# A change to a kernel

A Trainium2 kernel in raw Bass. Each change is traced through the code before it is run; then its result is given, and at the end why.

## The inputs

From the reference program:

~~~python
D_MODEL = 1024
BATCH = 1
SEQ = 1024
DEPTH = 1
GLA_HEADS = 4
GLA_KEY_DIM = D_MODEL // 2
GLA_VALUE_DIM = D_MODEL
GLA_HEAD_K = GLA_KEY_DIM // GLA_HEADS
GLA_HEAD_V = GLA_VALUE_DIM // GLA_HEADS
GATE_RANK = 16
GATE_NORMALIZER = 16.0
CHUNK = 64
POOL_GROUPS = 4
POOL_WIDTH = D_MODEL // 2
POOL_GROUP_W = POOL_WIDTH // POOL_GROUPS
POOL_OUT_GROUP_W = D_MODEL // POOL_GROUPS
POOL_WINDOWS = (2, 4, 8, 16)
N_BRANCHES = 2
D_FF = -(-8 * D_MODEL // (3 * 256)) * 256
IN_WIDTH = 2 * GLA_KEY_DIM + 2 * GLA_VALUE_DIM + 2 * GATE_RANK + POOL_WIDTH + N_BRANCHES * D_MODEL
EPS = 1e-6
ML_HEADS = 4
ML_QK = 64
ML_V = 128
ML_CONV = 4
ML_CHUNK = 64
MLA_HEADS = 8
MLA_NOPE = 64
MLA_ROPE = 32
MLA_V = 64
MLA_Q_RANK = 256
MLA_KV_RANK = 128
ROPE_THETA = 10000.0
Q_BLOCK = 128
D_FF_2 = 4 * D_MODEL
ML_WIDTH = ML_HEADS * ML_V
MLA_WIDTH = MLA_HEADS * MLA_V
MIX_WIDTH = ML_WIDTH + MLA_WIDTH
QK_COLS = 2 * ML_HEADS * ML_QK
GATE_COLS = 2 * ML_HEADS
_drawn_inputs = setup_inputs
def setup_inputs(seed=0):
    out = dict(first_inputs(seed))
    for name, value in second_inputs(seed + 1).items():
        if name != "x":
            out[name + "_2"] = value
    return out
def setup_inputs(seed=0):
    import zlib
    import numpy as np
    out = dict(_drawn_inputs(seed))
    spreads = {}
    factors = {'b_decay_fwd': 3.6,
     'b_decay_bwd': 3.493,
     'conv_b_2': 23.009,
     'q_norm_2': 6.955,
     'kv_norm_2': 4.3,
     'ml_head_norm_2': 8.0}
    for name, (base, spread) in spreads.items():
        noise = np.random.default_rng([zlib.crc32(name.encode()), seed]).standard_normal(out[name].shape)
        drawn = base * np.exp(spread * noise) if base else spread * noise
        out[name] = jnp.asarray(drawn.astype(out[name].dtype))
    for name, factor in factors.items():
        out[name] = (out[name] * factor).astype(out[name].dtype)
    return out
~~~

## The kernel

This version passes the check below. Parts that the changes do not touch are left out, as marked.

~~~python
import itertools
from contextlib import ExitStack
import concourse.bass as bass
from concourse import mybir
ALU = mybir.AluOpType
ACT = mybir.ActivationFunctionType
AX = mybir.AxisListType
F32 = mybir.dt.float32
F32R = mybir.dt.float32r
I32 = mybir.dt.int32
BF16 = mybir.dt.bfloat16
P = 128
D = 1024
T = 1024
KT = D // P
# ... lines 16 to 34 left out
N_IN = 45
U_YA = U_IN + N_IN
U_WO = U_YA + KT
U_IN2 = U_WO + KT
N_IN2 = 17
U_QKV = U_IN2 + N_IN2
# ... lines 41 to 51 left out
THREE = {U_IN2 + 4} | {U_QKV + 2 * h for h in range(0, 8, 2)}
# ... lines 53 to 68 left out
P2 = P1O + 4 * len(HALF1)
CH2 = F2 // 8
P2O = P2 + 4 * CH2
N_PAIR = P2O + 4 * CH2
P1_LAST, P2_LAST = P2 - 1, N_PAIR - 1
# ... lines 74 to 114 left out
def nth(u):
    return u // 2 + 1
class Step:
    def __init__(self, c, s=0, i=0):
        self.c, self.s, self.i = c, s, i
    def __add__(self, k):
        return Step(self.c + k, self.s, self.i)
    def times(self, m, plus=0):
        v = self.c * m + plus
        return self.i * (self.s * m) + v if self.s else v
    @property
    def par(self):
        return self.c % 2
    def nth(self, plus=0):
        v = self.c // 2 + 1 + plus
        return self.i * (self.s // 2) + v if self.s else v
    def landed(self):
        return self.i * (8 * self.s) + LANDED[self.c] if self.s else LANDED[self.c]
SEMS = ("p_norm pt_out w_hi w_split unit_done sq_done sq_added norm_sum norm_mean rstd_ready hi_ready lo_ready "
        "consts_ready vec_loaded vec_t xt_tr cols_ready xt_ev x_spilled gla_loaded "
        "qk_loaded v_loaded r_loaded wup_zero z_ready vt_ready sc_ready kdt_ready kv_ready "
        "o_ready o_sum o_stored z_log vtok_ready e_ready sc_fwd kdtok_ready osq_ready r_silu o_rstd o_hi "
        "rmask_ready z_min la_ready b_step dec_ready qk_weighted sc_tile state_step o_norm o_gate "
        "o_lo wpool_loaded u_loaded yb_ready gates_sig merged_hi pool_consts pool_step "
        "pooled_ready merged_lo yb_scaled merged_ready g_again h_times y_made fin_done "
        "mla_loaded latent_hi rope_sin kr_copied vh_tok p_ready mixa_hi ang_step "
        "latent_lo cs_moved lat_loaded side_sq lat_sum lat_mean lat_rstd lat_normed q_copied q_a q_rope rs_inv mixa_lo s_stat "
        "vh_t s_ready pt_ready pv_ready gates_loaded conv_loaded mv_loaded om_loaded "
        "f_log mq_stored  qk_back w_summed num_copied den_ready hsq_sum conv_silu mv_tok om_sig st_exp h_sq h_rstd mixm_hi ml_consts w_ready "
        "m_step g_step conv_step st_w h_step mixm_lo am_t mv_t st_ready ho_ready "
        "y_scaled x_added out_t out_ev x3_turned x3_out").split()
PAIRED = ("x_loaded o_back gab_loaded  r_stored stored unit_out w_landed x_back x1_spilled").split()
LATER = {"sw_sum": ("z_log", 24), "sw_hi": ("e_ready", 32), "sw_lo": ("state_step", 56),
         "s_product": ("kv_ready", 16), "s_first": ("kdtok_ready", 8), "s_post": ("qk_weighted", 32),
         "s_pre": ("b_step", 24), "b_hi": ("vtok_ready", 8), "b_lo": ("la_ready", 8), "t_made": ("dec_ready", 8),
         "t_hi": ("osq_ready", 8), "t_lo": ("z_min", 8), "h_floor": ("o_norm", 16), "h_square": ("gates_sig", 16),
# ... lines 151 to 157 stand in the diff
            ("gla_loaded", 48), ("wpool_loaded", 16))
ROWS_LATER = (("conv_loaded", 16), ("mla_loaded", 32))
ODD_HEADS = (("merged_hi", 8), ("merged_lo", 8))
X1_BACK = (("sc_fwd", 4), ("sc_tile", 4), ("vt_ready", 8), ("o_ready", 8))
N_HID1 = len(PAIRS1)
BEFORE2 = {"b_hi": 12, "b_lo": 12, "t_made": 17, "t_hi": 16, "t_lo": 16, "h_floor": 3 * N_HID1,
           "h_square": 4 * N_HID1, "h_mixed": 4 * N_HID1,
           "hid_stored": (32 * ((N_HID1 + 1) // 2), 32 * (N_HID1 // 2))}
def two_block_kernel(nc, A, out):
    ctx = ExitStack()
    def dram(name, shape):
        return nc.dram_tensor(name, shape, F32, kind="Internal").ap()
    x_in = A["x"][0]
    w_in = A["w_in"][0].rearrange("(k p) n -> p k n", p=P)
    w_ya = A["w_branch_gla"][0].rearrange("(k p) n -> p k n", p=P)
    w_out = A["w_out"][0].rearrange("(k p) n -> p k n", p=P)
    w_f1 = A["w_ffn_in"][0].rearrange("(k p) n -> p k n", p=P)
    w_f1o = A["w_ffn_out"][0].rearrange("(k p) n -> p k n", p=P)
    w_in2 = A["w_in_2"][0].rearrange("(k p) n -> p k n", p=P)
    w_uq = A["w_uq_2"][0].rearrange("(k p) n -> p k n", p=P)
    w_ukv = A["w_ukv_2"][0].rearrange("(k p) n -> p k n", p=P)
    w_out2 = A["w_out_2"][0].rearrange("(k p) n -> p k n", p=P)
    w_up = A["w_up_2"][0].rearrange("(k p) n -> p k n", p=P)
    w_down = A["w_down_2"][0].rearrange("(k p) n -> p k n", p=P)
    proj = dram("proj", (N_IN * P, T))
    proj2 = dram("proj2", (N_IN2 * P, T))
# ... lines 184 to 192 left out
    with ctx:
        def sb(name, shape, dt=F32, c=ctx):
            return c.enter_context(nc.sbuf_tensor(name, shape, dt))
        S = {n: ctx.enter_context(nc.semaphore(n)) for n in SEMS}
# ... lines 197 to 202 left out
        def count(name, *v):
            if name in ("op_landed", "x1_back"):
                return S[name][v[0]], (OPERANDS if name == "op_landed" else X1_BACK)[v[0]][1] + v[1]
            if len(v) == 2:
                return S[name][v[0]], LATER_PAIRED[name][1][v[0]] + v[1]
            return S[name], LATER[name][1] + v[0]
# ... lines 209 to 215 left out
        PS = [ctx.enter_context(nc.psum_tensor(f"ps{i}", [P, T], F32)) for i in range(4)]
# ... lines 217 to 220 left out
        stage = sb("stage", [P, 2, T])
        ssq = sb("ssq", [P, T])
        rstd = sb("rstd", [P, T])
# ... lines 224 to 279 left out
            cb = sb("cb", [P, 4, T + 4], F32, s)
# ... lines 281 to 322 left out
        def load_unit(sp, u, src, nk=KT, parts=None):
            if u.c >= 2:
                sp.wait_ge(S["w_split"], u.times(1, -1))
            dst = raw[:, u.par, 0:nk * P].rearrange("p (k c) -> p k c", k=nk)
            for (a, b, s_) in parts or [(0, P, src)]:
                sp.dma_start(dst[:, :, a:b], s_).then_inc(S["w_landed"][u.par], 16)
# ... lines 329 to 331 left out
        def load_head(sp, h, i, parts):
            u, nk, s = head_unit(h, i)
            if h != 1:
                sp.wait_ge(S["w_split"], u.times(1, -3 if h else -1))
            dst = raw[:, u.par, s].rearrange("p (k c) -> p k c", k=nk)
            for (a, b, s_) in parts:
                sp.dma_start(dst[:, :, a:b], s_).then_inc(S[ODD_HEADS[i][0]] if h % 2 else S["w_landed"][u.par], 16)
        def split_head(pool, h, i):
# ... lines 340 to 346 left out
            if h in (0, 4):
                pool.wait_ge(S["unit_done"], u.times(1, -1))
            pool.tensor_tensor(hi, r, ones[:, 0:1].to_broadcast([P, nk * P]), ALU.mult).then_inc(S["w_hi"], 1)
            pool.wait_ge(S["w_hi"], u.times(1, 1))
# ... lines 351 to 354 left out
        def split_unit(pool, u, nk=KT, pieces=1):
            n = nk * P // pieces
            pool.wait_ge(S["w_landed"][u.par], u.landed())
            if u.c >= 2:
                pool.wait_ge(S["unit_done"], u.times(1, -1))
# ... lines 360 to 363 left out
            pool.wait_ge(S["w_hi"], u.times(1, 1))
# ... lines 365 to 367 left out
        def split_hi(act, u):
            act.wait_ge(S["w_landed"][u.par], u.landed())
            act.wait_ge(S["unit_done"], u.times(1, -1))
            act.activation(whi[:, u.par, :], raw[:, u.par, :], ACT.Copy).then_inc(S["w_hi"], 1)
        def split_lo(pool, u):
            pool.wait_ge(S["w_hi"], u.times(1, 1))
            pool.tensor_tensor(wlo[:, u.par, :], raw[:, u.par, :], whi[:, u.par, :].bitcast(F32), ALU.subtract)\
                .then_inc(S["w_split"], 1)
        def mm_unit(pe, u, xhi, xlo, nk=KT, wait_k=None, pair=None, to=None, ks=None, w=None, begin=True, end=True,
                    halves=(0, 1), back=-1):
            pe.wait_ge(S["w_split"], u.times(1, 1))
            if pair is not None:
                pe.wait_ge(S["unit_out"][(u.c - 1) % 2], nth(u.c - 1))
            elif u.c >= 2:
                pe.wait_ge(S["unit_out"][u.par], u.nth(back))
# ... lines 383 to 395 left out
            if end:
                mm.then_inc(S["unit_done"], 1)
        def norm_square(act, name, k, src):
# ... lines 399 to 401 left out
            act.activation(stage[:, m % 2, :], src, ACT.Square).then_inc(S["sq_done"], 1)
        def norm_add(dve, name, k, src=None):
            m = SQ_BASE[name] + k
            sq = stage[:, m % 2, :] if src is None else src
# ... lines 406 to 428 left out
        def norm_sum(pe, name, nk, ps=2):
# ... lines 430 to 443 left out
        def norm_root(act, name, dst, ps=2):
            act.wait_ge(S["norm_sum"], 2 * (NORM_AT[name] + 1))
            act.activation(dst, PS[ps][:, :], ACT.Sqrt).then_inc(S["rstd_ready"], 1)
# ... lines 447 to 455 left out
        def norm_act(act, name, ready, g=None, hi=None, src=acc, nk=KT, dst=rstd):
# ... lines 457 to 461 left out
            norm_root(act, name, dst[:, :])
# ... lines 463 to 472 left out
        def stores_before(u, first, before):
            f = first if first % 2 == u.par else first + 1
            return u.nth(-(f // 2 + 1) + before[u.par])
        def store_dve(dve, u, first, before, pair=None):
            dve.wait_ge(S["unit_done"], u.times(1, 1))
            if not (u.s == 0 and stores_before(u, first, before) == 0):
                v = stores_before(u, first, before)
                dve.wait_ge(S["stored"][u.par], v * 16)
            dve.tensor_tensor(stage[:, u.par, :], PS[u.par if pair is None else pair][:, :], rstd[:, :],
                              ALU.mult).then_inc(S["unit_out"][u.par], 1)
        def store_act(act, u, dst):
            act.wait_ge(S["unit_out"][u.par], u.nth())
            act.dma_start(dst, stage[:, u.par, :]).then_inc(S["stored"][u.par], 16)
        ALL_IN = (16 * ((N_IN + 1) // 2), 16 * (N_IN // 2))
        B2 = ((N_IN + 1) // 2, N_IN // 2)
        N0_IN2 = sum((U_IN2 + j) % 2 == 0 for j in range(N_IN2))
        ALL_IN2 = (ALL_IN[0] + 16 * N0_IN2, ALL_IN[1] + 16 * (N_IN2 - N0_IN2))
        def all_stored(eng, counts):
            for i in range(2):
                eng.wait_ge(S["stored"][i], counts[i])
# ... lines 493 to 571 left out
        def in_act(act):
            def do(e, u, c0, j, r0=None):
                store_act(e, u, proj[bass.ds(r0, P), :] if j is None else proj[j * P:(j + 1) * P, :])
            in_steps(act, do)
        def in_dve(dve):
            dve.wait_ge(S["rstd_ready"], NORM_AT["mix"] + 1)
            in_steps(dve, lambda e, u, c0, j, r0=None: store_dve(e, u, 0, (0, 0)))
# ... lines 579 to 594 left out
        def gla_sp(sp):
            sp.wait_ge(S["x_spilled"], 16)
            sp.wait_ge(S["stored"][1], 16)
# ... lines 598 to 610 left out
            for i in range(2):
                sp.wait_ge(S["stored"][i], 16 * (10 - i))
# ... lines 613 to 616 left out
            for i in range(2):
                sp.wait_ge(S["stored"][i], 16 * ((MID0 + 1 - i) // 2))
            for h in range(GH):
                for i in range(MIDS):
# ... lines 621 to 624 left out
                    sp.wait_ge(S["unit_out"][u.par], u.nth())
                    sp.dma_start(proj[u.c * P:(u.c + 1) * P, :], stage[:, u.par, :])\
                      .then_inc(S["stored"][u.par], 16)
# ... lines 628 to 647 left out
        def gla_pe(pe):
            pe.wait_ge(S["gla_loaded"], 48)
            pe.wait_ge(S["unit_out"][1], MID0 // 2)
            def z(h, d):
# ... lines 652 to 658 left out
                mm.then_inc(S["z_ready"], 1)
# ... lines 660 to 674 left out
            def scores(h, d):
# ... lines 676 to 679 left out
                if d == 1:
                    u = Step(MID0 + MIDS * h + 1)
                    pe.wait_ge(S["unit_out"][u.par], u.nth())
# ... lines 683 to 727 left out
            def mid_unit(h, i, amid=None):
# ... lines 729 to 732 left out
                elif i != 2:
                    v = Step(u.c - 1)
                    pe.wait_ge(S["unit_out"][v.par], v.nth())
# ... lines 736 to 768 left out
        def gla_act(act):
# ... lines 770 to 774 left out
            def gate_log(h, d):
                n = 2 * h + d
                bias = col("b_decay_bwd" if d else "b_decay_fwd", h)
                act.wait_ge(S["z_ready"], n + 1)
# ... lines 779 to 835 left out
        def gla_dve(dve):
# ... lines 837 to 843 left out
            def evacuate(h, i):
                store_dve(dve, Step(MID0 + MIDS * h + i), 0, (0, 0), pair=mid_bank(i))
# ... lines 846 to 970 left out
        def merge_sp(sp):
            sp.wait_ge(S["unit_done"], N_IN)
# ... lines 973 to 995 left out
        def merge_pe(pe):
            def ya(j):
                u = Step(U_YA + j)
                if j == 0:
                    pe.wait_ge(S["unit_out"][par(N_IN - 1)], nth(N_IN - 1))
# ... lines 1001 to 1025 left out
        def merge_act(act):
# ... lines 1027 to 1034 left out
            for j in range(KT):
# ... lines 1036 to 1038 left out
                act.activation(m1hi[:, j, :], stage[:, j % 2, :], ACT.Copy).then_inc(S["merged_hi"], 1)
        def merge_dve(dve):
# ... lines 1041 to 1043 left out
            dve.wait_ge(S["z_ready"], 2 * GH)
# ... lines 1045 to 1071 left out
            def split_lo(j):
                dve.wait_ge(S["merged_hi"], j + 1)
                dve.tensor_tensor(m1lo[:, j, :], stage[:, j % 2, :], m1hi[:, j, :].bitcast(F32), ALU.subtract)\
                   .then_inc(S["merged_lo"], 1)
            pool(0)
            for j in range(KT):
                a, b = gab[j % 2]
                u = Step(U_YA + j)
                dve.wait_ge(S["unit_done"], u.times(1, 1))
                dve.wait_ge(S["gates_sig"], 2 * j + 1)
                dve.tensor_tensor(a, ya_bank(j)[:, :], a, ALU.mult).then_inc(S["unit_out"][u.par], 1)
# ... lines 1083 to 1090 left out
                dve.wait_ge(S["unit_out"][u.par], u.nth())
                dve.wait_ge(S["yb_scaled"], j + 1)
                dve.tensor_tensor(stage[:, j % 2, :], a, b, ALU.add).then_inc(S["merged_ready"], 1)
            split_lo(KT - 1)
        def wo_sp(sp):
# ... lines 1096 to 1104 left out
            for k in range(4, KT):
                if k == 6:
                    sp.wait_ge(S["w_split"], U_WO + KT)
                if k == 7:
                    sp.wait_ge(S["unit_done"], U_WO + KT)
# ... lines 1110 to 1112 left out
        def x1_spill(sp, k):
            u = Step(U_WO + k)
            sp.wait_ge(S["unit_out"][u.par], u.nth())
# ... lines 1116 to 1135 left out
        def wo_act(act):
            for k in range(KT):
# ... lines 1138 to 1141 left out
                act.wait_ge(S["unit_out"][u.par], u.nth())
# ... lines 1143 to 1149 left out
                act.activation(stage[:, 1, :], acc[:, k, :], ACT.Square).then_inc(S["sq_done"], 1)
# ... lines 1151 to 1159 left out
        def y_act(act, k):
# ... lines 1161 to 1163 left out
            else:
                act.wait_ge(S["unit_done"], U_WO + KT)
# ... lines 1166 to 1169 left out
        def add_dve(dve, u, j, ps):
            dve.wait_ge(S["unit_done"], u.times(1, 1))
            dve.tensor_tensor(acc[:, j, :], ps[:, :], acc[:, j, :], ALU.add)\
               .then_inc(S["unit_out"][u.par], 1)
# ... lines 1174 to 1188 left out
        def square_sum1(dve, k):
            dve.wait_ge(S["sq_done"], SQF + k + 1)
            dve.wait_ge(S["sq_added"], SQF + k)
            if k == 0:
                dve.wait_ge(S["rstd_ready"], NORM_AT["ffn"])
                dve.tensor_copy(ssq[:, :], stage[:, 1, :]).then_inc(S["sq_added"], 1)
            else:
                dve.tensor_tensor(ssq[:, :], ssq[:, :], stage[:, 1, :], ALU.add).then_inc(S["sq_added"], 1)
# ... lines 1197 to 1288 left out
        def f1_pe(pe):
# ... lines 1290 to 1292 left out
            for i in range(2):
                pe.wait_ge(S["unit_out"][(u + i).par], (u + i).nth())
# ... lines 1295 to 1315 left out
        def f1_act(act):
# ... lines 1317 to 1328 left out
            act.wait_ge(*count("t_made", made("T4", 0)))
            act.wait_ge(*count("t_lo", 5))
            for b in range(2):
                root = act.activation(rstd2[:, b * HALF:(b + 1) * HALF], SPREAD1[b], ACT.Sqrt)
            root.then_inc(S["rstd_ready"], 1)
            t34_hi(act, 1, 0)
            weight_hi(act, 8)
            t34_hi(act, 1, 1)
            weight_hi(act, 9)
            for k in range(2, 4):
                t34_hi(act, 1, k)
            weight_hi(act, 10)
            for k in range(4):
                act.activation(hi_of(0, 6)[:, k, :], y_of(k), ACT.Copy).then_inc(S["b_hi"], 1)
            for m in range(11, 13):
                weight_hi(act, m)
            for which in range(4):
                silu_act(act, 0, which)
                weight_hi(act, 13 + which)
            weight_hi(act, 17)
            for p in range(2, P2):
                first_act(act, p)
                for i in range(7):
                    pair_act(act, p, i)
# ... lines 1353 to 1363 stand in the diff
            n, t = {"22": (6, H2), "11": (0, H1), "21": (4, H1), "12": (3, H2)}[what]
            if what == "11":
                dve.wait_ge(*count("s_product", done(p, 4)))
                dve.tensor_tensor(hidden(i, 0), bank(p, 4), rstd2[:, H1], ALU.mult).then_inc(S["s_post"], 1)
                return
            post_sum(dve, p, what, hidden(i, n))
            dve.wait_ge(*count("s_post", posted(p, what)))
            dve.tensor_tensor(hidden(i, n), hidden(i, n), rstd2[:, t], ALU.mult).then_inc(S["h_floor"], 1)
        def gate_again(dve, i, which):
            n, t = ((6, H2), (0, H1), (4, H1), (3, H2))[which]
            dve.wait_ge(*count("h_square", 4 * i + which + 1))
            dve.tensor_tensor(hidden(i, n), hidden(i, n), rstd2[:, t], ALU.mult).then_inc(S["g_again"], 1)
        def up_post(dve, p, what):
            i = p // 2
            n, x, at = {"22": (6, 1, 1), "11": (0, None, 2), "21": (4, 2, 3), "12": (3, 5, 4)}[what]
            if what == "11":
                dve.wait_ge(*count("s_product", done(p, 4)))
                dve.wait_ge(S["g_again"], 4 * i + at)
                dve.tensor_tensor(hidden(i, 0), bank(p, 4), hidden(i, 0), ALU.mult).then_inc(S["s_post"], 1)
                return
            post_sum(dve, p, what, hidden(i, x))
            dve.wait_ge(*count("s_post", posted(p, what)))
            dve.wait_ge(S["g_again"], 4 * i + at)
            dve.tensor_tensor(hidden(i, n), hidden(i, n), hidden(i, x), ALU.mult).then_inc(S["h_times"], 1)
# ... lines 1388 to 1401 left out
        def f1_dve(dve):
# ... lines 1403 to 1410 left out
            t3_dve(dve, 3)
            t34_lo(dve, 0, 2)
            t34_lo(dve, 0, 3)
            for k in range(1, 4):
                t4_dve(dve, k)
                t34_lo(dve, 1, k - 1)
            t34_lo(dve, 1, 3)
            post_u2(dve, 1)
            post_u3(dve, 0)
            for k in range(4):
                y_lo(dve, k)
            for k in (KT - 2, KT - 1):
                x1_spilled(dve, k)
            dve.wait_ge(*count("t_lo", 16))
            dve.wait_ge(*count("b_lo", 12))
            dve.wait_ge(S["rstd_ready"], NORM_AT["ffn"] + 1)
            for what in OUTS_OF_PAIR[2:]:
                gate_post(dve, 0, what)
            post_u3(dve, 1)
            for which, what in enumerate(OUTS_OF_PAIR[2:]):
                gate_again(dve, 0, which)
                up_post(dve, 1, what)
            for p in range(2, P1O):
# ... lines 1434 to 1443 stand in the diff
            next_lo(dve, p, 0)
            post_u2(dve, p)
            if gate:
                mix1_dve(dve, i - 1, (0, 1))
            else:
                gate_again(dve, i, 0)
                gate_again(dve, i, 1)
            next_lo(dve, p, 1)
            post_u3(dve, p)
            if gate:
                mix1_dve(dve, i - 1, (2, 3))
                if i >= 2:
                    dve.wait_ge(*count("hid_stored", i % 2, 32 * (i // 2)))
            else:
                gate_again(dve, i, 2)
                gate_again(dve, i, 3)
            next_lo(dve, p, 2)
            for n, what in enumerate(OUTS_OF_PAIR[2:]):
                if gate:
                    gate_post(dve, p, what)
                else:
                    up_post(dve, p, what)
                next_lo(dve, p, 3 + n)
# ... lines 1467 to 1470 left out
        def fin_ready(eng, n):
            eng.wait_ge(*count("s_post", posted(P1_LAST - 3 + n // 2, "21" if n == 6 else "12")))
# ... lines 1473 to 1480 left out
        def fin_hi(act, n):
            k = FIN[n]
            fin_ready(act, n)
            act.wait_ge(*count("s_product", done(P1_LAST, 0 if k >= 4 else 5)))
            act.activation(g1hi[:, k, :], acc[:, k, :], ACT.Copy, scale=gg[:, k:k + 1]).then_inc(S["hi_ready"], 1)
        def fin_lo(dve, n):
            k = FIN[n]
            dve.wait_ge(*count("s_product", done(P1_LAST, 2 if k >= 4 else 1)))
            dve.wait_ge(S["hi_ready"], OPERAND["mix2"] + n + 1)
            dve.scalar_tensor_tensor(out=g1lo[:, k, :], in0=acc[:, k, :], scalar=gg[:, k:k + 1],
                                     in1=g1hi[:, k, :].bitcast(F32), op0=ALU.mult, op1=ALU.subtract)\
               .then_inc(S["lo_ready"], 1)
        def fin_add(dve, n):
            m = SQ_BASE["final"] + n
            dve.wait_ge(S["sq_done"], m + 1)
            if n == 0:
                dve.tensor_copy(ssqA[:, :], sqa[:, :]).then_inc(S["sq_added"], 1)
            else:
                dve.wait_ge(S["sq_added"], m)
                dve.tensor_tensor(ssqA[:, :], ssqA[:, :], sqa[:, :], ALU.add).then_inc(S["sq_added"], 1)
            dve.wait_ge(S["side_sq"], n + 1)
            if n == 0:
                dve.tensor_copy(ssqB[:, :], sqb_[:, :]).then_inc(S["fin_done"], 1)
            else:
# ... lines 1505 to 1517 stand in the diff
                pool.wait_ge(S["w_landed"][u.par], u.landed())
                pool.tensor_tensor(whi_in2[:, :], raw_in2[:, :], ones[:, 0:1].to_broadcast([P, KT * P]), ALU.mult)\
                    .then_inc(S["w_hi"], 1)
                pool.wait_ge(S["w_hi"], u.c + 1)
                pool.tensor_tensor(wlo_in2[:, :], raw_in2[:, :], whi_in2[:, :].bitcast(F32), ALU.subtract)\
                    .then_inc(S["w_split"], 1)
            else:
                pool.wait_ge(*count("sw_lo", parted(AT[P1_LAST, 6])))
                pool.wait_ge(*count("s_product", done(P1_LAST, 3)))
                split_unit(pool, u)
        def fin_pe(pe):
            pe.wait_ge(S["sq_added"], SQ_BASE["final"] + KT)
            sum_tokens(pe, 2, [ssqA]).then_inc(S["norm_sum"], 1)
            pe.wait_ge(S["fin_done"], KT)
            sum_tokens(pe, 3, [ssqB]).then_inc(S["norm_sum"], 1)
        def fin_spread(pe):
            f = 3 * NORM_AT["final"]
            pe.wait_ge(S["norm_mean"], f + 3)
            spread_tokens(pe, 2, ssq).then_inc(S["norm_sum"], 1)
            pe.wait_ge(S["norm_mean"], f + 6)
            spread_tokens(pe, 3, ssq2).then_inc(S["norm_sum"], 1)
        def fin_means(dve):
            norm_mean(dve, "final", KT)
# ... lines 1541 to 1563 left out
        def in2_sp(sp):
            for j, t in enumerate(IN2_ORDER):
                if j == 0:
                    sp.wait_ge(*count("s_product", done(LAST[3], 6)))
                    sp.dma_start(raw_in2[:, :].rearrange("p (k c) -> p k c", k=KT),
                                 w_in2[:, :, IN2_COLS[t]:IN2_COLS[t] + P]).then_inc(S["w_landed"][par(U_IN2)], 16)
                    continue
                if j in (1, 2):
                    sp.wait_ge(*count("sw_lo", parted(AT[P1_LAST - 2 + j, 6])))
                if t < 16:
                    load_unit(sp, Step(U_IN2 + j), w_in2[:, :, IN2_COLS[t]:IN2_COLS[t] + P])
                else:
                    load_unit(sp, Step(U_IN2 + j), None, parts=[
                        (0, 96, w_in2[:, :, KR0 - 64:KR0 + 32]), (96, 112, w_in2[:, :, KR0 + 16:KR0 + 32]),
                        (112, 128, w_in2[:, :, KR0:KR0 + 16])])
                if j == 4:
                    gates_sp(sp)
                if j == 8:
                    for i in range(3, 5):
                        sp.wait_ge(S["stored"][(U_IN2 + i) % 2], stored2(i))
                    sp.dma_start(lat[:, :, :], tile_of(proj2, 13, 3)).then_inc(S["lat_loaded"], 16)
                    sp.dma_start(KR, proj2[16 * P + 64:17 * P, :]).then_inc(S["lat_loaded"], 16)
                if j == 12:
                    for i in range(7, 9):
                        sp.wait_ge(S["stored"][(U_IN2 + i) % 2], stored2(i))
                    sp.dma_start(cb[:, :, 3:3 + T], tile_of(proj2, 0, 4)).then_inc(S["conv_loaded"], 16)
                if 8 <= j < 12:
                    rows_sp(sp, 2 * (j - 8))
        def stored2(j):
            return ALL_IN[(U_IN2 + j) % 2] + 16 * (j // 2 + 1)
        def in2_pool(pool):
            for j in range(N_IN2):
                if j >= 2:
                    split_unit(pool, Step(U_IN2 + j))
                if j == 2:
                    pool.wait_ge(S["unit_done"], U_IN2 + 2)
                    pool.memset(cb[:, :, 0:3], 0.0).then_inc(S["ml_consts"], 1)
        def in2_pe(pe):
            pe.wait_ge(*count("s_post", posted(P1_LAST - 1, "12")))
            for j in range(N_IN2):
                if j == 0:
                    mm_unit(pe, Step(U_IN2), g1hi, g1lo, ks=FIN, w=(whi_in2, wlo_in2), wait_k=lambda k:
# ... lines 1606 to 1613 stand in the diff
                    pe.wait_ge(S["rstd_ready"], NORM_AT["mix2"] + 1)
                    for w, row in enumerate((arow, mrow)):
                        for i in range(C):
                            tr = pe.transpose(PS[2][:, 32 * w + 4 * i:32 * w + 4 * i + 4],
                                              row[:, i * P:(i + 1) * P], ident[0:4, 0:4])
                    tr.then_inc(S["am_t"], 1)
                if j == 9:
                    pe.wait_ge(S["side_sq"], KT + 3)
                    sum_tokens(pe, 3, [lat_s[:, 0, :], lat_s[:, 1, :]]).then_inc(S["lat_sum"], 1)
                    sum_tokens(pe, 2, [lat_s[:, 2, :]]).then_inc(S["lat_sum"], 1)
                if j == 11:
                    for i in range(2):
                        pe.wait_ge(S["lat_mean"], 3 * i + 3)
                        spread_tokens(pe, 3 - i, lat_r[:, i, :]).then_inc(S["lat_sum"], 1)
# ... lines 1628 to 1635 stand in the diff
                if j == 8:
                    act.wait_ge(S["am_t"], 1)
                    act.activation(acol, PS[2][:, 0:32], ACT.Copy)
                    act.activation(emcol[:, :], PS[2][:, 32:64], ACT.Exp, scale=-1.0)
                    act.wait_ge(S["lat_loaded"], 32)
                    for k in range(3):
                        act.activation(lat_s[:, k, :], lat[:, k, :], ACT.Square).then_inc(S["side_sq"], 1)
                if j == 9:
                    act.wait_ge(S["ang_step"], 10)
                    act.activation(CS, CSQ, ACT.Sin).then_inc(S["rope_sin"], 1)
                if j == 11:
                    for i in range(2):
                        act.wait_ge(S["lat_sum"], 4)
                        act.activation(lat_r[:, i, :], PS[3 - i][:, :], ACT.Sqrt).then_inc(S["lat_rstd"], 1)
                if j == 12:
                    for k in range(3):
                        act.wait_ge(S["lat_normed"], k + 1)
                        gain = col("q_norm_2", k) if k < 2 else col("kv_norm_2", 0)
                        act.activation(m2hi[:, k, :], lat[:, k, :], ACT.Copy, scale=gain)\
                           .then_inc(S["latent_hi"], 1)
                if 13 <= j < 17:
                    t = j - 13
                    act.wait_ge(S["conv_step"], 4 * t + 4)
                    act.activation(cq[:, t, :], cq[:, t, :], ACT.Silu).then_inc(S["conv_silu"], 1)
                    act.wait_ge(S["conv_silu"], t + 1)
                    act.dma_start(mq_d[t * P:(t + 1) * P, :], cq[:, t, :]).then_inc(S["mq_stored"], 16)
# ... lines 1662 to 1669 stand in the diff
                if 4 <= j < 8:
                    rows_dve(dve, 2 * (j - 4))
                    rows_dve(dve, 2 * (j - 4) + 1)
                if j == 8:
                    angles(dve, 0)
                if j == 9:
                    angles(dve, 1)
                if j == 10:
                    lat_means(dve)
                    rope_key(dve)
                if j == 12:
                    for k in range(3):
                        dve.wait_ge(S["lat_rstd"], k // 2 + 1)
                        dve.tensor_tensor(lat[:, k, :], lat[:, k, :], lat_r[:, k // 2, :], ALU.mult)\
                           .then_inc(S["lat_normed"], 1)
                if j == 13:
                    for k in range(3):
                        gain = col("q_norm_2", k) if k < 2 else col("kv_norm_2", 0)
                        dve.wait_ge(S["latent_hi"], k + 1)
                        dve.scalar_tensor_tensor(out=m2lo[:, k, :], in0=lat[:, k, :], scalar=gain,
                                                 in1=m2hi[:, k, :].bitcast(F32), op0=ALU.mult,
                                                 op1=ALU.subtract).then_inc(S["latent_lo"], 1)
                if 12 <= j < 16:
# ... lines 1693 to 1745 left out
        def gates_sp(sp):
            sp.wait_ge(S["x_spilled"], 32)
            sp.wait_ge(S["stored"][U_IN2 % 2], stored2(0))
            sp.dma_start(CSQ.bitcast(I32), A["positions_2"].to_broadcast([64, T])).then_inc(S["mla_loaded"], 16)
            sp.dma_start(ptab, A["rope_table"]).then_inc(S["mla_loaded"], 16)
            sp.dma_start(ig, proj2[12 * P:12 * P + 4, :]).then_inc(S["gates_loaded"], 16)
            sp.dma_start(fz, proj2[12 * P + 4:12 * P + 8, :]).then_inc(S["gates_loaded"], 16)
# ... lines 1753 to 1815 left out
        def mla_sp(sp):
            for h in range(8):
# ... lines 1818 to 1822 left out
                if h == 2:
                    sp.wait_ge(S["unit_done"], U_QKV)
# ... lines 1825 to 1838 left out
        def mla_act(act):
            act.wait_ge(S["unit_done"], U_QKV)
            act.wait_ge(S["cs_moved"], 1)
            for h in range(8):
# ... lines 1843 to 1845 left out
                act.wait_ge(S["unit_done"], uq.times(1, 1))
# ... lines 1847 to 1849 left out
                act.wait_ge(S["unit_done"], uk.times(1, 1))
# ... lines 1851 to 1853 left out
                act.activation(VTH[RP, :], PS[uk.par][RP, :], ACT.Copy).then_inc(S["unit_out"][uk.par], 1)
# ... lines 1855 to 1894 left out
        def mla_dve(dve):
            dve.wait_ge(S["unit_done"], U_QKV)
# ... lines 1897 to 1899 left out
            for h in range(8):
                uq = Step(U_QKV + 2 * h)
                q = q_bank(h)
                dve.wait_ge(S["unit_done"], uq.times(1, 1))
# ... lines 1904 to 1909 left out
                dve.tensor_tensor(x4[RO, 1, :], q[SW, :], ROT[SW, :], ALU.mult).then_inc(S["unit_out"][uq.par], 1)
                dve.wait_ge(S["unit_out"][uq.par], uq.nth())
# ... lines 1912 to 1938 left out
        def mla_pe(pe):
            def turn_values(h):
                uk = Step(U_QKV + 2 * h + 1)
                pe.wait_ge(S["unit_out"][uk.par], uk.nth())
# ... lines 1943 to 1989 left out
            pe.wait_ge(S["unit_out"][par(U_QKV)], Step(U_QKV + 12).nth())
# ... lines 1991 to 1993 left out
            pe.wait_ge(S["unit_out"][par(U_QKV + 1)], Step(U_QKV + 15).nth())
            scores(1)
            pe.wait_ge(S["unit_out"][par(U_QKV)], Step(U_QKV + 14).nth())
# ... lines 1997 to 2012 left out
        def om_sp(sp, h):
# ... lines 2014 to 2017 left out
            sp.dma_start(omT[h % 2], proj2[(8 + h) * P:(9 + h) * P, :]).then_inc(S["om_loaded"], 16)
        head_q = [stage[:, 0, :], ssq[:, :]] + [at(f"head_q{h}", [P, T], kb)[:, :] for h, kb in ((2, 179.5), (3, 187.5))]
        head_k = [stage[:, 1, :], rstd[:, :]] + [at(f"head_k{h}", [P, T], kb)[:, :] for h, kb in ((2, 183.5), (3, 191.5))]
# ... lines 2021 to 2047 left out
        def mlstm_sp(sp):
# ... lines 2049 to 2053 left out
            sp.dma_start(vTm, proj2[4 * P:5 * P, :]).then_inc(S["mv_loaded"], 16)
            for n in range(NS):
# ... lines 2056 to 2063 left out
                if J == 3 and h < 3:
                    sp.wait_ge(S["mv_t"], h + 1)
                    sp.dma_start(vTm, proj2[(5 + h) * P:(6 + h) * P, :]).then_inc(S["mv_loaded"], 16)
# ... lines 2067 to 2234 left out
        def turn_v(pe, h):
            pe.wait_ge(S["mv_loaded"], 16 * (h + 1))
# ... lines 2237 to 2314 left out
        xt = [[stage[:, i, HALF:T] for i in range(2)],
# ... lines 2316 to 2367 left out
        def half_sum(pe, t):
            m = SQ_BASE[PM[t]] + (KT, KT - 2)[t] - 1
            for i, src in enumerate((ssq[:, HT[t]], stage[:, m % 2, 0:HALF])):
# ... lines 2371 to 2399 left out
        def wo2_act(act):
            def tile(n):
                j, t = TILES2[n]
                u = Step(U_WO2 + n)
                act.wait_ge(S["unit_done"], u.times(1, 1))
# ... lines 2405 to 2409 left out
                else:
                    m = SQ_BASE[PM[t]] + (j, j - 2)[t]
                    act.wait_ge(S["sq_added"], m - 1)
                    act.activation(stage[:, m % 2, 0:HALF], PS[u.par][:, HT[t]], ACT.Square).then_inc(S["sq_done"], 1)
                    a = HT[t]
                act.activation(acc[:, j, a], PS[u.par][:, a], ACT.Copy, scale=col("norm_post_mix_2", j))\
                   .then_inc(S["unit_out"][u.par], 1)
            def root(t):
                act.wait_ge(S["norm_sum"], 2 * (NORM_AT[PM[t]] + 1))
                act.activation(rstd[:, HT[t]], PS[2][:, HT[t]], ACT.Sqrt).then_inc(S["rstd_ready"], 1)
# ... lines 2420 to 2481 left out
        def wo2_dve(dve):
            def add(t, j):
# ... lines 2484 to 2486 left out
                dve.tensor_tensor(ssq[:, HT[t]], ssq[:, HT[t]], stage[:, m % 2, 0:HALF], ALU.add)\
# ... lines 2488 to 2501 left out
            def residual(t, n):
# ... lines 2503 to 2507 left out
                dve.tensor_tensor(x, x, rstd[:, HT[t]], ALU.mult).then_inc(S["y_scaled"], 1)
# ... lines 2509 to 2620 left out
        def weight_sums(pool, p, which):
# ... lines 2622 to 2631 left out
            elif which == 2:
# ... lines 2633 to 2635 left out
                if p == 0:
                    pool.wait_ge(S["unit_done"], U_WO + KT)
# ... lines 2638 to 2646 left out
        def weight_hi(act, m):
# ... lines 2648 to 2656 left out
            if m in (0, 2):
                act.wait_ge(S["unit_done"], U_WO + KT - (1, None, 0)[m])
# ... lines 2659 to 2662 left out
            if M2 <= m < M2 + 2:
                act.wait_ge(S["unit_done"], U_END - 1 + m - M2)
# ... lines 2665 to 2724 left out
        def parted_hi(act, r):
# ... lines 2726 to 2729 left out
            if r in (2, 3, 5):
                act.wait_ge(*count("x3_last_spilled", 16 * KT))
# ... lines 2732 to 2853 left out
        def hidden_store(sp, i, c, t):
            dst = hid_d[c * 28 * P:(c + 1) * 28 * P, :].rearrange("(r k p) t -> p r k t", r=7, k=4)[:, :, t, :]
            if i % 2 == 0:
                sp.dma_start(dst[:, 0:5, :], hb0[0][:, :, :]).then_inc(S["hid_stored"][0], 16)
                sp.dma_start(dst[:, 5:7, :], hb0[1][:, :, :]).then_inc(S["hid_stored"][0], 16)
            else:
                sp.dma_start(dst[:, 0:6, :], hb1[0][:, :, :]).then_inc(S["hid_stored"][1], 16)
                sp.dma_start(dst[:, 6:7, :], hb1[1][:, :, :]).then_inc(S["hid_stored"][1], 16)
# ... lines 2862 to 2874 left out
        def x3_sp(sp, first, end):
            for m in range(first, end):
# ... lines 2877 to 2879 left out
                sp.dma_start(x3_d.rearrange("(c p) d -> p c d", p=P)[:, 4 * t:4 * t + 4, k * P:(k + 1) * P],
                             xt[t][n % len(xt[t])].rearrange("p (c d) -> p c d", c=4))\
                  .then_inc(S["x3_spilled"][n % 2] if t == 0 else S["x3_last_spilled"], 16)
        def f2_sp(sp):
# ... lines 2884 to 2887 left out
            sp.wait_ge(S["unit_done"], U_END)
# ... lines 2889 to 2908 left out
        def f2_pe(pe):
            for i in range(2):
                u = U_END - 2 + i
                pe.wait_ge(S["unit_out"][par(u)], nth(u))
# ... lines 2913 to 3024 left out
        def output_dve(dve, p):
# ... lines 3026 to 3046 left out
            change_dve(dve, p, 1)
            post_u2(dve, p)
            next_lo(dve, p, 1)
            if p == P1O + 1:
                mix1_dve(dve, N_HID1 - 1, (2, 3))
            if p == P2O + 1:
                mix2_dve(dve, P2O - P2 - 1, (2, 3))
            if p == P2O:
                dve.wait_ge(*count2("hid_stored", 0, 32 * ((P2O - P2) // 2)))
            if p == P2O + 2:
                dve.wait_ge(*count2("hid_stored", 1, 32 * ((P2O - P2) // 2)))
            if 0 <= p - P1O < 4:
                dve.wait_ge(*count("x1_back", p - P1O, 32 if p == P1O + 1 else 16))
            if not fresh_sum:
                pre(n1, H2, u2_of(p), "u2")
                pre(n2, H1, u2_of(p), "u2")
            post_u3(dve, p)
            next_lo(dve, p, 2)
            if not fresh_sum:
                pre(n2, H2, u3_, "u3")
            change_dve(dve, p, 3)
            if fresh_sum:
                post_sum(dve, p, "22", acc[:, n2, H2])
# ... lines 3070 to 3077 stand in the diff
            if fresh_sum:
                dve.wait_ge(*count("s_product", done(p, 4)))
# ... lines 3080 to 3085 stand in the diff
            else:
                if p == P2_LAST:
                    end_block_adds(dve)
                post(5, n2, H1, 2)
            if p == P2_LAST:
                end_gain(dve, 2)
                end_scale(dve, 0)
# ... lines 3093 to 3100 stand in the diff
            else:
# ... lines 3102 to 3108 stand in the diff
                hidden_dve(dve, p)
            for p in range(P2O, N_PAIR):
                output_dve(dve, p)
        TURNS = [n for pair in OUT2[:3] for n in pair]
        POST = SQ_BASE["post_mlp"]
        def end_squares(act, p):
            t = p - N_PAIR + 4
            act.wait_ge(*count("s_post", posted(p, "12")))
            for i, k in enumerate(OUT2[t]):
                m = POST + 2 * t + i
                act.wait_ge(S["sq_added"], m - 1)
                act.activation(sqe[:, m % 2, :], acc[:, k, :], ACT.Square).then_inc(S["sq_done"], 1)
            for k in OUT2[t]:
                act.wait_ge(S["sq_done"], POST + 2 * t + 2)
                act.activation(acc[:, k, :], acc[:, k, :], ACT.Copy, scale=col("norm_post_mlp_2", k))\
                   .then_inc(S["y_gained"], 1)
        def end_adds(dve, p):
            for i in range(2):
                m = POST + 2 * (p - N_PAIR + 4) + i
                dve.wait_ge(S["sq_done"], m + 1)
                dve.wait_ge(S["sq_added"], m)
                if m == POST:
                    ins = dve.tensor_copy(ssqe[:, :], sqe[:, m % 2, :])
                else:
# ... lines 3133 to 3359 left out
~~~

## The check

Each version is built for the chip and then run in the instruction-level simulator with its race detector on. The run must end, and the outputs must be finite and agree with the reference within bounds. A version can fail by a data race, a semaphore race, a deadlock, NaN or inf, wrong values, a read of memory that it has not written, or a refusal by the build. The simulator fills memory that was never written with NaN and refuses most reads of bytes that still belong to an earlier tile.

## Change 1, to the kernel above

~~~diff
--- before.py
+++ after.py
@@ -151,7 +151,7 @@
          "h_mixed": ("o_gate", 16), "op_hi": ("o_hi", 8), "op_lo": ("o_lo", 8), "y_gained": ("sc_ready", 8),
          "out_row": ("kdt_ready", 8), "x3_squared": ("g_step", 24), "x3_summed": ("conv_step", 16), "qk_high": ("yb_ready", 8),
          "qk_low": ("yb_scaled", 8), "s_masked": ("o_sum", 8),
-         "x3_last_spilled": ("mv_loaded", 64)}
+         "x3_last_spilled": ("mv_loaded", 64), "unit_rooted": ("z_ready", 8)}
 LATER_PAIRED = {"sw_landed": ("gab_loaded", (128, 128)), "hid_stored": ("o_back", (80, 16)),
                 "x3_back": ("x_loaded", (16, 16)), "x3_spilled": ("x1_spilled", (64, 64))}
 OPERANDS = (("r_loaded", 64), ("v_loaded", 64), ("qk_loaded", 128), ("o_stored", 96), ("u_loaded", 64),
@@ -1353,11 +1353,14 @@
                     change_act(act, p, i)
                     if p < P1O and p % 2 == 0 and i in (3, 4, 5):
                         silu_act(act, p // 2, i - 3)
-                    if P1_LAST - 3 < p and i in (1, 4):
+                    if P1_LAST - 3 < p and i == 1 or P1_LAST - 3 < p < P1_LAST and i == 4:
                         fin_squares(act, 2 * (p - P1_LAST + 2) + i // 4)
+                    if p == P1_LAST and i == 4:
+                        for n in range(3):
+                            fin_hi(act, n)
                 if p < P1O and p % 2 == 0:
                     silu_act(act, p // 2, 3)
-            for n in range(KT):
+            for n in range(3, KT):
                 fin_hi(act, n)
         def gate_post(dve, p, what):
             i = p // 2
@@ -1434,10 +1437,9 @@
                 f1_in_dve(dve, p)
             for p in range(P1O, P2):
                 output_dve(dve, p)
-            fin_lo(dve, 3)
-            for n in range(4, KT):
+            for n in range(3, KT):
                 fin_lo(dve, n)
-            for n in (KT - 2, KT - 1):
+            for n in range(KT - 4, KT):
                 fin_add(dve, n)
         def f1_in_dve(dve, p):
             i, gate = p // 2, p % 2 == 0
@@ -1505,13 +1507,27 @@
                 dve.wait_ge(S["fin_done"], n)
                 dve.tensor_tensor(ssqB[:, :], ssqB[:, :], sqb_[:, :], ALU.add).then_inc(S["fin_done"], 1)
         def fin_act(act):
-            for n in (KT - 2, KT - 1):
+            for n in range(KT - 3, KT):
                 fin_squares(act, n)
+            for j in range(2):
+                unit_as_is(act, Step(U_IN2 + j))
             f = 2 * NORM_AT["final"]
             act.wait_ge(S["norm_sum"], f + 3)
             act.activation(r1, PS[2][:, :], ACT.Sqrt).then_inc(S["rstd_ready"], 1)
             act.wait_ge(S["norm_sum"], f + 4)
             act.activation(rstd[:, :], PS[3][:, :], ACT.Sqrt).then_inc(S["rstd_ready"], 1)
+        def unit_as_is(act, u):
+            act.wait_ge(S["unit_done"], u.times(1, 1))
+            act.wait_ge(S["stored"][u.par], 16 * stores_before(u, U_IN2, B2))
+            act.activation(stage[:, u.par, :], PS[u.par][:, :], ACT.Copy).then_inc(S["unit_out"][u.par], 1)
+        def unit_root(dve, u):
+            dve.wait_ge(S["unit_out"][u.par], u.nth())
+            dve.tensor_tensor(stage[:, u.par, :], stage[:, u.par, :], rstd[:, :], ALU.mult)\
+               .then_inc(S["unit_rooted"], 1)
+        def rooted_act(act, j, dst):
+            u = Step(U_IN2 + j)
+            act.wait_ge(*count("unit_rooted", j + 1))
+            act.dma_start(dst, stage[:, u.par, :]).then_inc(S["stored"][u.par], 16)
         def in2_weights_pool(pool, i):
             u = Step(U_IN2 + i)
             if i == 0:
@@ -1606,8 +1622,8 @@
                             pe.wait_ge(S["lo_ready"], OPERAND["mix2"] + FIN.index(k) + 1))
                 else:
                     mm_unit(pe, Step(U_IN2 + j), g1hi, g1lo,
-                            wait_k=(lambda k: fin_spread(pe) if k == 3 else None) if j == 1 else None)
-                if j == 0:
+                            wait_k=(lambda k: fin_spread(pe) if k == 3 else None) if j == 2 else None)
+                if j == 1:
                     fin_pe(pe)
                 if j == 8:
                     pe.wait_ge(S["g_step"], 3 * C - 1)
@@ -1628,8 +1644,11 @@
         def in2_act(act):
             for j in range(N_IN2):
                 t = IN2_ORDER[j]
-                store_act(act, Step(U_IN2 + j), proj2[t * P:(t + 1) * P, :])
-                if j == 0:
+                if j < 2:
+                    rooted_act(act, j, proj2[t * P:(t + 1) * P, :])
+                else:
+                    store_act(act, Step(U_IN2 + j), proj2[t * P:(t + 1) * P, :])
+                if j == 1:
                     spill2_act(act)
                 if j == 2:
                     gates_act(act)
@@ -1662,8 +1681,11 @@
         def in2_dve(dve):
             dve.wait_ge(S["rstd_ready"], NORM_AT["mix2"] + 1)
             for j in range(N_IN2):
-                store_dve(dve, Step(U_IN2 + j), U_IN2, B2)
-                if j == 0:
+                if j < 2:
+                    unit_root(dve, Step(U_IN2 + j))
+                else:
+                    store_dve(dve, Step(U_IN2 + j), U_IN2, B2)
+                if j == 1:
                     fin_dve(dve)
                 if j == 3:
                     gates_dve(dve)
@@ -3070,8 +3092,10 @@
             else:
                 post(3, n2, H2, 3)
             next_lo(dve, p, 3)
-            if P1_LAST - 3 < p < P2:
+            if P1_LAST - 3 < p < P1_LAST:
                 fin_add(dve, 2 * (p - P1_LAST + 2))
+            if p == P1_LAST:
+                fin_lo(dve, 0)
             if N_PAIR - 4 < p:
                 end_adds(dve, p - 1)
             change_dve(dve, p, 4)
@@ -3080,6 +3104,8 @@
                 dve.tensor_copy(acc[:, n1, H1], bank(p, 4)).then_inc(S["s_post"], 1)
             else:
                 post(4, n1, H1, 0)
+            if p == P1_LAST:
+                fin_lo(dve, 1)
             next_lo(dve, p, 4)
             if fresh_sum:
                 post_sum(dve, p, "21", acc[:, n2, H1])
@@ -3093,8 +3119,7 @@
                 end_rows(dve, 0, 2)
             next_lo(dve, p, 5)
             if p == P1_LAST:
-                for n in range(3):
-                    fin_lo(dve, n)
+                fin_lo(dve, 2)
             change_dve(dve, p, 6)
             if fresh_sum:
                 post_sum(dve, p, "12", acc[:, n1, H2])
@@ -3102,7 +3127,7 @@
                 post(6, n1, H2, 1)
             next_lo(dve, p, 6)
             change_dve(dve, p, 7)
-            if P1_LAST - 3 < p < P2:
+            if P1_LAST - 3 < p < P1_LAST:
                 fin_add(dve, 2 * (p - P1_LAST + 2) + 1)
         def f2_dve(dve):
             for p in range(P2, P2O):
~~~

### Trace

1. The hunks in order.
   - Alias table: `unit_rooted` on `z_ready` with base 8.
   - `f1_act`: at `P1_LAST`, `fin_squares` for n=5 leaves the loop and `fin_hi` 0..2 moves to i==4; the tail does `fin_hi` 3..7.
   - `f1_dve` tail: `fin_lo` 3..7, then `fin_add` 4..7.
   - `fin_act`: squares 5..7, then `unit_as_is` for units 0 and 1 (PS[par] to `stage`, `unit_out`). New helpers `unit_root` (DVE, `stage` times `rstd`) and `rooted_act` (DMA store).
   - `in2_pe`: `fin_spread` moves from unit 1 to unit 2, `fin_pe` from after unit 0 to after unit 1.
   - `in2_act` and `in2_dve`: units 0 and 1 use the new helpers; `spill2_act` and `fin_dve` move to j==1.
   - `output_dve`: at `P1_LAST` both `fin_add` calls go, and `fin_lo` 0, 1, 2 spread over three places.

2. Does `z_ready` really stop at 8? `z(h, d)` does `mm.then_inc(S["z_ready"], 1)` for four heads and two directions: 8. `gate_log` waits for at most 2h+d+1 = 8, and `merge_dve` runs `dve.wait_ge(S["z_ready"], 2 * GH)` = 8. No printed entry of `LATER`, `LATER_PAIRED`, `OPERANDS`, `ROWS_LATER`, `ODD_HEADS` or `X1_BACK` uses `z_ready`. The roots raise it to 9 and 10; `count("unit_rooted", j + 1)` waits for 9 and 10. DVE itself waited for 8 earlier, so the new increments are ordered behind PE's. The count agrees.

3. Square indices. On ACT, i==1 at `P1_LAST`-2, -1, 0 gives n = 0, 2, 4; i==4 at -2 and -1 gives n = 1, 3; `fin_act` gives 5, 6, 7. On DVE, the pairs -2 and -1 add 0, 1, 2, 3 and the tail adds `range(KT - 4, KT)` = 4..7. Each index occurs once and in order, so `sq_done`, `side_sq`, `sq_added` and `fin_done` keep their meaning.

4. Do the adds and squares block each other? ACT does square 4 at i==1, `fin_hi` 0..7, then squares 5..7. DVE does `fin_lo` 0..7, which need only `hi_ready`, and then add 4, whose square is already issued. Square 5 can at worst want add 4, which waits for nothing on ACT that lies behind square 5. No cycle here.

5. Can the moved `fin_hi` stall? `fin_ready` for n=0, 1 wants the "12" post of `P1_LAST`-3, for n=2 that of `P1_LAST`-2; DVE is past both. The other wait is `done(P1_LAST, 0 if k >= 4 else 5)`. If `FIN[0]` were below 4, ACT would need product 5 while DVE sits in `fin_lo(dve, 0)` before `post(4, ...)`. Product 5 would then have to start without post 4 or `change_dve(dve, p, 4)`. But `FIN`, `bank` and the product waits are left out. The printed lines give no cycle.

6. `fin_lo` data: it waits for `done(P1_LAST, 2 or 1)` and for `hi_ready` at n+1. At position 0 DVE is past post 3, so the products it names are complete. `acc[:, k, :]` for n = 0, 1, 2 is final by step 5. `hi_ready` and `lo_ready` are still incremented in the order n = 0..7. Whether `g1hi` and `g1lo` overlay something ACT or DVE still touches in steps 5 and 6 depends on left-out addresses; the retained `s_product` waits cover PE's reads.

7. Unit 1 now runs before `fin_pe`. Formerly the `sq_added` wait in `fin_pe` also proved that DVE had finished reading the banks of `P1_LAST`. Is PS[1] overwritten too early? Unit 0 waits, for each k of `FIN`, for `lo_ready` up to n=7. `fin_lo(dve, 7)` is issued after every post of `P1_LAST`, with operands that DVE makes in its tail. DVE is a strict in-order queue with a pipeline flush between operations, though the Trainium skill's page "VectorE: DVE Perf Modes" warns that this flush is no fence for a same-engine read-after-write. Here the question is a read of PSUM finishing before a later DVE instruction completes, which in-order execution gives. Unit 1 comes after unit 0, so PS[1] is free and all of `g1hi` and `g1lo` is ready.

8. Weights of unit 1: `split_unit` waits for `unit_done` at u.c-1 = `U_IN2`, the previous unit's completion, not for `fin_pe`. The unit is not starved.

9. `unit_as_is` counts. For c = `U_IN2` or `U_IN2`+1, `stores_before` yields 0 + B2[par]. ACT therefore waits for `stored` at 16·23 on parity 0 and 16·22 on parity 1, with N_IN = 45. That is what `store_dve` awaited for the same units, and these stores belong to block one, so they are met. `unit_done` is awaited at `U_IN2`+1 and +2.

10. Does PE wait for something behind ACT's root? PE does unit 0, unit 1, `fin_pe`, then unit 2. Unit 2 needs `unit_out` from `unit_as_is` 0, issued before ACT's wait for `norm_sum` at f+3. `fin_pe` needs adds 4..7 from DVE, which need only ACT's squares. DVE makes the means; PE at k==3 of unit 2 does `fin_spread`; ACT roots; DVE passes `rstd_ready` and starts `unit_root`. Unit 4 waits for the DVE evacuation of unit 2. The chain is acyclic. During unit 2 the group in PS[0] is open while spreads go to PS[2] and PS[3], which are separate banks, so no bits of its group are cleared.

11. `stage` handover: ACT writes and increments `unit_out`; `unit_root` waits `u.nth()`; the result increments `unit_rooted`; `rooted_act` waits for it and the DMA increments `stored`. Unit 2's `store_dve` waits for B2[0]+1 stores. So read-after-write and write-after-read are both covered. The in-place product has both SBUF inputs over all 128 partitions, legal for VectorE. ACT's increments of `unit_out` are followed by DVE's for unit 2 only after DVE waited for that value: no semaphore ambiguity.

12. Is another buffer in `stage` alive at that moment? `unit_as_is` is now ordered before adds up to 7 finish, and `fin_pe` and the means come after it. If `sqa`, `sqb_`, `ssqA`, `ssqB` or `ssq2` lay in `stage`, this would race. Their addresses are left out. `ssq` and `rstd` are separate allocations, and the last printed use of `stage` before this is the "ffn" sum, long done. This remains open without evidence for overlap.

13. `fin_dve` and `spill2_act` both move to j==1, keeping their pairing. `gates_sp` waits for `x_spilled` 32 on SP only after the load for j==4, and units 2 to 4 on PE do not depend on it. `stored2(0)` still counts one store of the first parity. No stall.

14. Weighing. Counts, order of increments and bank reuse close. The riskiest new access is ACT's early write of `stage`, closed by its `stored` wait for DMA and by `unit_rooted` for the store, with an overlay of the square buffers the one unseen threat, a race if real. The second risk is `fin_hi` at i==4 against product 5. Neither is shown by the printed code, so a pass is forecast.

Verdict before the run: it passes the check (chance of passing: 73 in 100).

### Result

The version failed with a data race.

~~~text
RaceCondition: Single-core race (core 0)
WRITE(cb) without proper synchronization with prior op READ(sq_sum_a_135) which is PE instruction #6363, but this WRITE is only synchronized with PE instructions through #6355.
Prior Instruction I-12784 :  PE Matmult out=[dt.float32@ps2_set+896:[[1024, 128], [1, 128]]] in=[dt.float32@ones_set:[[128, 128], [1, 128]], dt.float32@sq_sum_a_135_set+896:[[1024, 128], [1, 128]]] start_tensor_calc=True stop_tensor_calc=True tile_size=(128, 128) tile_position=(0, 0)  update:S[norm_sum]++1
Current Instruction I-2016 :  PL Memset wait:S[unit_done]>=63 out=[dt.float32@cb_set:[[4112, 128], [1028, 4], [1, 3]]] mode=Const constant=0  update:S[ml_consts]++1
~~~

## Trying a fix

The Pool `memset` of `cb[:, :, 0:3]` waits for `unit_done` 63, which is `U_IN2 + 2`, the end of unit 1. PE #6363 carries `norm_sum` and reads `sq_sum_a` at column 896, so it is the last matmul of the `ssqA` sum in `fin_pe`. It stands eight past #6355, likely the last matmul of unit 1. The two buffers evidently overlap. Formerly `fin_pe` preceded unit 1 and `fin_spread` lay inside it, so count 63 covered both. The hunk with `if j == 1:` and `if j == 2` moved them one unit later, and the memset kept its count. A repair has to order the memset behind the reported read, and perhaps behind the spreads too. Waiting for unit 2, `U_IN2 + 3`, restores that order; a wait on the sums alone would omit the spreads.

~~~diff
--- before.py
+++ after.py
@@ -1613,5 +1613,5 @@
                     split_unit(pool, Step(U_IN2 + j))
                 if j == 2:
-                    pool.wait_ge(S["unit_done"], U_IN2 + 2)
+                    pool.wait_ge(S["unit_done"], U_IN2 + 3)
                     pool.memset(cb[:, :, 0:3], 0.0).then_inc(S["ml_consts"], 1)
         def in2_pe(pe):
~~~

Unit 2 follows `fin_pe` and contains `fin_spread` on PE, so its `unit_done` covers every such read. Pool has already issued the split of unit 2 before this wait, and the printed lines of unit 2 want nothing from Pool after the memset, so no cycle appears. The split of unit 3 merely waits for unit 2. The remaining risk is another overlay, in left-out code, that relied on the old place of `fin_pe` or `fin_dve`. Chance of passing: 84 in 100.

The patched version passed the check.

The run confirms that a wait through unit 2 clears the reported race and that the whole version then passes; the patched version was not run on a chip. The patch cures the fault. It gives up Pool's overlap of the split of unit 3 with unit 2. That split itself asks only for count 63, the end of unit 1; it waits for unit 2 now because the memset's wait stands ahead of it in Pool's queue. Placed after the split at j == 4, the memset would find count 64 already awaited there. That the spreads need covering is a guess at left-out addresses; no run tested it alone.

## Why change 1 failed

The rule comes from the message: a write must be ordered after earlier reads of the same bytes.

Before the change that order came from PE's queue: `fin_pe` stood ahead of unit 1, and TensorE matmuls complete in program order, so the end of unit 1 also proved the sums read.

A chip could be harmed too. The architecture page of the Trainium skill calls unsynchronised access by independent engines a real hazard, and zeros in the partial squares would change the norm (not run).

The trace in hindsight. No step visited `in2_pool`. Step 13 checked what else moved to j == 1, but never asked which waits on `unit_done` had relied on `fin_pe` standing before unit 1. Step 12 asked whether the square buffers overlay `stage`, the wrong partner.

The printed wait was the clue. A memset of `cb` that waits for `U_IN2 + 2` suggests that some earlier access has to be protected. `whi_in2` is finished with at `U_IN2 + 1`, and `g1hi` is read by later units as well. `fin_pe`, and the `fin_spread` that lay inside unit 1, are the printed PE work in between that fits.

Parities were also wrong, since U_IN2 = 61 is odd. Unit 1 uses PS[0], not PS[1] as step 7 says. Unit 2 uses PS[1], not PS[0] as step 10 says. The store count in step 11 is B2[1] + 1, not B2[0] + 1. In step 8, waiting for `unit_done` at 61 proves unit 60 done, not the previous unit 61. Step 12 says that `unit_as_is` is ordered before the adds finish and that `fin_pe` comes after it, but no printed wait orders them so: `fin_pe` follows unit 1 in PE's queue and may run beside ACT's copies. Step 4 says that the `fin_lo` calls need only `hi_ready`; each also waits for `s_product`, as step 6 has it. None of these slips caused the failure. Step 14 calls an overlay of the square buffers on `stage` the one unseen threat, and so leaves out the overlay with `cb` that failed.

To carry over. When work on an in-order engine moves past an instruction that increments a counter, search every engine's waits on that counter and check whether any used its old value to prove the moved work finished, especially before a write to a buffer that may share their bytes.
